# A change to a kernel

A Trainium2 kernel in raw Bass. Each change is traced through the code before it is run; then its result is given, and at the end why.

## The inputs

From the reference program:

~~~python
D_MODEL = 1024
BATCH = 1
SEQ = 128
DEPTH = 2
DEC_BATCH = 1
DEC_SEQ = 256
PAST_LEN = 128
GRID_W = 64
N_ATTN_LAYERS = (DEPTH + 1) // 2
N_FOURIER_LAYERS = DEPTH // 2
HEAD_DIM = 64
ATTN_WIDTH = D_MODEL // 2
N_HEADS = ATTN_WIDTH // HEAD_DIM
N_KV_HEADS = N_HEADS // 4
KV_GROUPS = N_HEADS // N_KV_HEADS
KV_WIDTH = N_KV_HEADS * HEAD_DIM
WINDOW = 128
Q_BLOCK = 128
POOL_WINDOWS = (2, 4, 8, 16)
POOL_GROUPS = len(POOL_WINDOWS)
POOL_WIDTH = D_MODEL // 2
POOL_GROUP_DIM = POOL_WIDTH // POOL_GROUPS
MIX_IN_A = ATTN_WIDTH + 2 * KV_WIDTH + POOL_WIDTH
MIX_OUT_A = ATTN_WIDTH + POOL_WIDTH
FOURIER_GROUPS = 4
FOURIER_WIDTH = D_MODEL
FOURIER_GROUP_DIM = FOURIER_WIDTH // FOURIER_GROUPS
N_EXPERT_GROUPS = 4
EXPERTS_PER_GROUP = 4
N_EXPERTS = N_EXPERT_GROUPS * EXPERTS_PER_GROUP
TOP_K = 2
D_EXPERT = D_MODEL // 2
ROPE_THETA = 10000.0
EPS = 1e-6
NEG = -1e30
kernel_name = "hybrid_dit_window_pool_fourier_hmoe_step"
~~~

The reference program's inputs, by name, type and shape:

~~~text
x_prompt: float32 [1, 128, 1024]
x_sample: float32 [1, 256, 1024]
cache_k: float32 [1, 1, 128, 2, 64]
cache_v: float32 [1, 1, 128, 2, 64]
c: float32 [1, 1024]
c_ctx: float32 [1024]
ada_w: float32 [2, 1024, 6144]
ada_b: float32 [2, 6144]
norm_mix: float32 [2, 1024]
norm_ffn: float32 [2, 1024]
a_w_in: float32 [1, 1024, 1280]
a_q_norm: float32 [1, 64]
a_k_norm: float32 [1, 64]
a_sink: float32 [1, 8]
pool_w: float32 [1, 4, 128, 128]
pool_scale: float32 [1, 512]
a_w_out: float32 [1, 1024, 1024]
f_w_in: float32 [1, 1024, 1024]
f_w_out: float32 [1, 1024, 1024]
router_g_w: float32 [2, 1024, 4]
router_g_b: float32 [2, 4]
router_e_w: float32 [2, 1024, 16]
router_e_b: float32 [2, 16]
moe_w1: float32 [2, 16, 1024, 512]
moe_w3: float32 [2, 16, 1024, 512]
moe_w2: float32 [2, 16, 512, 1024]
~~~

## The kernel

This version passes the check below. Parts that the changes do not touch are left out, as marked.

~~~python
from contextlib import ExitStack
import concourse.bass as bass
from concourse import mybir
import numpy as np
F32 = mybir.dt.float32
F32R = mybir.dt.float32r
BF16 = mybir.dt.bfloat16
I32 = mybir.dt.int32
ALU = mybir.AluOpType
ACT = mybir.ActivationFunctionType
AX = mybir.AxisListType
P = 128
D = 1024
KT = D // P
L = 2
SEQ = 128
DEC = 256
TOK = SEQ + DEC
NT = TOK // P
# ... lines 20 to 30 left out
NE = 16
NG = 4
EPG = 4
DE = 512
FC = DE // P
FG = 4
FD = D // FG
HALF = 512
BLK = 64
PAIRS = 2 * TOK
NPAIR = NE // 2
QUAD = 4 * BLK
NQUAD = NE // 4
NOV = (PAIRS - NE) // BLK
# ... lines 45 to 49 left out
NS = 6
SLOT = KT * HALF
ADA_C = 6 * D // HALF
W_IN_COLS = [256, 512, 512]
ADA = [(0, n) for n in range(10)] + [(1, n) for n in (0, 1, 2, 3, 6, 7, 8, 9)] + [(0, 10), (0, 11)] + \
      [(1, n) for n in (4, 5, 10, 11)]
GATE_CHUNKS = (4, 5, 10, 11)
MIX_GATE = [ADA.index((l, 4)) for l in range(L)]
LAST_GATE = [ADA.index((l, 10)) for l in range(L)]
# ... lines 59 to 142 left out
class Turns:
# ... lines 144 to 146 left out
        self.last = {}
        self.of = {}
    def fill(self, key, who, bank=None):
        if bank is None:
            bank = self.banks[self.at % len(self.banks)]
            self.at += 1
        self.filled += 1
        before = None
        if bank in self.last:
# ... lines 156 to 159 left out
        self.last[bank] = key
# ... lines 161 to 164 left out
    def add(self, key, who, bank=None):
# ... lines 166 to 169 left out
        self.last = {}
def plan():
# ... lines 172 to 187 left out
    def norm(s, *tiles, step=t.add):
        for t_ in tiles:
            for q in range(2):
                step(("norm", s, t_, q), "dve" if q else "act")
    def project(l):
        for hh in range(2):
# ... lines 194 to 219 left out
    norm(0, 0, 1, step=t.fill)
# ... lines 221 to 297 left out
def build(nc, x_prompt, x_sample, cache_k, cache_v, ada_w,
# ... lines 299 to 301 left out
    turn, marks = plan()
# ... lines 303 to 324 left out
    R_MIX, R_FFN, R_CCTX, R_C, R_PS = 0, L * KT, 2 * L * KT, 2 * L * KT + KT, 2 * L * KT + 2 * KT
# ... lines 326 to 328 left out
    with ctx:
# ... lines 330 to 343 left out
        ring = sb("ring", [P, NS, SLOT])
        x = sb("x", [P, NT, D])
        h = sb("h", [P, NT, D])
        T = sb("T", [P, KT, TOK])
        Z = sb("Z", [P, 7424])
        gate_b = sb("gate_b", [P, 2, D])
        special = sb("special", [P, max(N_ATT, N_FOUR)])
        cst = sb("cst", [P, N_CONST])
        before_bf, ones_bf = (sb(f"{k}_bf", [P, P], BF16)[:, :] for k in ("before", "ones"))
# ... lines 353 to 384 left out
        PL = hflat[:, 0:NH * TOK].rearrange("p (h n) -> p h n", h=NH)
# ... lines 386 to 412 left out
        aT = zone(2 * FC * BLK).rearrange("p (u k s) -> p u k s", u=2, k=FC)
# ... lines 414 to 418 left out
        gated_rows = xT[:, 1].rearrange("p k s -> p (k s)")[:, 0:D]
# ... lines 420 to 425 left out
        acc = T[:, :, :].rearrange("p k n -> p (k n)").rearrange("p (t n) -> p t n", t=NT)
# ... lines 427 to 450 left out
        eidf = rtile(NOV + 1)
        tri_p = rtile(NE, NE)
        cmp_j = tri_p[:, 0:NOV, :]
        assert rat[0] <= NH * P
        plan_i = sb("plan_i", [P, NOV + 1], I32)
        ys = sb("ys", [P, 2, D], F32R)
        Cs = sb("Cs", [P, 2, TOK], F32R)
        row_weight = sb("row_weight", [P, 2])
# ... lines 459 to 467 left out
        ident = con("ident")
        banks = [ctx.enter_context(nc.psum_tensor(f"bank{i}", [P, HALF], F32)) for i in range(8)]
        psU, psT = banks[0:2]
        psC = psU
# ... lines 472 to 478 stand in the diff
        x_in = [sem(f"x_in{t}") for t in range(NT)]
        special_in = sem("special_in")
        full = sem("full")
        act_emptied = sem("act_emptied")
        dve_emptied = sem("dve_emptied")
        emptied = {"act": act_emptied, "dve": dve_emptied}
# ... lines 485 to 487 left out
        h_low_out = sem("h_low_out")
# ... lines 489 to 500 left out
        x_ready = sem("x_ready")
# ... lines 502 to 504 left out
        plan_ready = sem("plan_ready")
        middle_out_done = sem("middle_out_done")
        sums_ready = sem("sums_ready")
        late_half = sem("late_half")
        out_done = sem("out_done")
        kv_out_done = sem("kv_out_done")
        steps = ("sel_ready",
# ... lines 512 to 518 left out
                 "act_cols",
                 "comb_full",
                 "comb_out",
                 "down_full",
                 "down_high",
                 "down_out",
                 "back_full",
                 "back_out")
        pairs = [{k: sem(f"{k}_{l}") for k in steps} for l in range(L)]
        overs = [{k: sem(f"over_{k}_{l}") for k in steps + ("weights", "done")} for l in range(L)]
        block = ctx.enter_context(nc.Block())
        def last_use(n):
            for l in range(L):
                q = n - n_exp[l]
                if 0 <= q < 3 * NE:
# ... lines 534 to 540 stand in the diff
            for first, keys in ((N_WIN, [("z", c, NT - 1) for c in range(len(W_IN_COLS))]),
                                (N_WOUT, [("out", 0, c, NT - 1) for c in range(2)]),
                                (N_FIN, [("uT", 4 * c + 3) for c in range(2)]),
                                (N_FOUT, [("out", 1, c, NT - 1) for c in range(2)])):
                if first <= n < first + len(keys):
                    return full, turn[keys[n - first]][1]
        def read_turn(n):
            return turn[("gate", n, 1) if ADA[n][1] in GATE_CHUNKS else ("adaT", n)]
        def stage_bank(key, e):
            bank, n, who, k, before = turn[key]
# ... lines 551 to 553 left out
            return banks[bank]
        taken = {"act": 0, "dve": 0}
        loads = {small_in: 0, params_in: 0}
        def small_load(e, dst, src, which):
            loads[which] += 16
            e.dma_start(dst, src).then_inc(which, 16)
        @block.sync
        def _(sp):
            def weights(n, src):
                if n >= NS:
                    sp.wait_ge(*last_use(n - NS))
                sp.dma_start(ring[:, n % NS, 0:src.shape[1]], src).then_inc(arrived[n % NS], 16)
            def parameters():
                for l in range(L):
                    small_load(sp, router_w[:, l, :, 0:NG], router_g_w[l].rearrange("(k p) n -> p k n", p=P), params_in)
                    small_load(sp, router_w[:, l, :, NG:NG + NE], router_e_w[l].rearrange("(k p) n -> p k n", p=P), params_in)
                    small_load(sp, router_b[:, l, 0:NG], router_g_b[l:l + 1, :].to_broadcast([P, NG]), params_in)
                    small_load(sp, router_b[:, l, NG:], router_e_b[l:l + 1, :].to_broadcast([P, NE]), params_in)
                small_load(sp, sink_in[:, :], a_sink[0:1, :].to_broadcast([P, NH]), params_in)
                small_load(sp, qk_gain[:, 0, :], a_q_norm[0:1, :].to_broadcast([P, HD]), params_in)
                small_load(sp, qk_gain[:, 1, :], a_k_norm[0:1, :].to_broadcast([P, HD]), params_in)
                small_load(sp, pool_ws[:, :, :], pool_w[0].rearrange("g c d -> c g d"), params_in)
                small_load(sp, ckT_in[:, :], cache_k[0, 0].rearrange("s h d -> s (h d)"), params_in)
                small_load(sp, cv[:, :], cache_v[0, 0].rearrange("s h d -> s (h d)"), params_in)
                sp.dma_start(special[:, 0:N_ATT], att_const).then_inc(special_in, 16)
            small_load(sp, rows[:, :], row_in[0:N_ROWS, :], small_in)
            small_load(sp, brows[:, :], row_in[N_ROWS:N_ROWS + N_BROWS, :], small_in)
            small_load(sp, cst[:, :], const, small_in)
            for n, src in enumerate(before0):
                weights(n, src)
                if n in (2, 3):
                    t = n - 1
                    sp.dma_start(x[:, t, :], x_sample[0, (t - 1) * P:t * P, :]).then_inc(x_in[t], 16)
                if n == NS - 1:
                    sp.wait_ge(zeroed, 1)
                    parameters()
            for l in range(L):
                n0, s, o = n_exp[l], pairs[l], overs[l]
                if l == 1:
                    for n, src in enumerate(before1):
                        weights(N_MIX1 + n, src)
                def expert(e, k, w):
                    n = n0 + k
                    sp.dma_start(ring[:, n % NS, :], w[l, bass.ds(e, 1), :, :].rearrange("a p n -> p (a n)"))\
                      .then_inc(arrived[n % NS], 16)
                items = [(0, moe_w1), (0, moe_w3), (1, moe_w1), (1, moe_w3), (0, moe_w2), (1, moe_w2)]
# ... lines 600 to 626 stand in the diff
                sp.dma_start(dst, x[:, i, :]).then_inc(out_done, 16)
            sp.wait_ge(out_done, 16 * NT)
            sp.wait_ge(kv_out_done, 32)
        @block.gpsimd
        def _(gp):
# ... lines 632 to 636 left out
            for l in range(L):
                for t in range(NT):
                    gp.wait_ge(act_emptied, turn[("tokens", l, t, 1)][3])
                    gp.tensor_tensor(h_low[:, t, :], h[:, t, :], h_high[t][:, :], ALU.subtract).then_inc(h_low_out, 1)
                last = turn[("tokens", l, NT - 1, 1)]
                gp.wait_ge(full, last[1])
                gp.memset(acc[:, :, :], 0.0).then_inc(zeroed, 1)
        @block.scalar
        def _(act):
            act.dma_start(x[:, 0, :], x_prompt[0]).then_inc(x_in[0], 16)
            def emptied_inc(ins):
                ins.then_inc(act_emptied, 1)
            def rms(s, t):
                if s == 0:
                    act.wait_ge(x_in[t], 16)
                else:
                    act.wait_ge(x_ready, NT * (s - 1) + t + 1)
                act.activation(h[:, t, :], x[:, t, :], ACT.Square, accum_out=stat[:, 0, t:t + 1])
                act.drain()
                act.activation(stat[:, 1, t:t + 1], stat[:, 0, t:t + 1], ACT.Sqrt, scale=1.0 / D, bias=con("eps"))\
                   .then_inc(rms_ready, 1)
            def ada_product(n):
# ... lines 659 to 661 left out
                emptied_inc(act.activation(ada_row[:, n % 2, :], b[:, :], ACT.Copy))
            def ada_read(n):
                l, cc = ADA[n]
                if cc in GATE_CHUNKS:
                    s = 2 * l + (cc >= 10)
                    if s > 0:
                        act.wait_ge(x_ready, NT * s)
# ... lines 669 to 677 left out
            def affine(s, t):
# ... lines 679 to 682 left out
                for k in range(4):
                    last = act.activation(T[:, k, t * P:(t + 1) * P], b[:, k * P:(k + 1) * P], ACT.Identity,
                                          scale=mcol[:, l, 3 * f + 1, k, c:c + 1], bias=mcol[:, l, 3 * f, k, c:c + 1])
# ... lines 686 to 732 left out
            act.wait_ge(dve_emptied, turn[("z", 1, 2)][3])
            act.wait_ge(act_emptied, turn[("z", 1, 1)][3])
            act.activation(sq[:, :, :], z[:, :, 0:QKW], ACT.Square).then_inc(qk_squares, 1)
            act.wait_ge(qk_sums, 1)
            act.activation(rsq, ssq, ACT.Sqrt, scale=1.0 / HD, bias=con("eps")).then_inc(qk_rms_ready, 1)
            for i in range(NT):
                z_copy(2, i)
            for g in range(NPG + 1):
                if g < NPG:
                    b = stage_bank(("pool", g), act)
                    if g >= 2:
                        act.wait_ge(full, turn[("pooled", g - 2)][1])
                    emptied_inc(act.activation(pooled[:, g % 2, :], b[:, 0:TOK], ACT.Copy))
                if g > 0:
                    b = stage_bank(("pooled", g - 1), act)
                    emptied_inc(act.activation(T[:, 4 + g - 1, :], b[:, 0:TOK], ACT.Identity,
                                               scale=colv[:, R_PS + g - 1:R_PS + g]))
# ... lines 750 to 775 left out
            def tokens(l, i):
                for hh in range(2):
                    b = stage_bank(("tokens", l, i, hh), act)
                    act.activation(h_high[i][:, HALF * hh:HALF * (hh + 1)], b[:, :], ACT.Copy)
                    emptied_inc(act.activation(h[:, i, HALF * hh:HALF * (hh + 1)], b[:, :], ACT.Copy))
            def moe(l):
                def up_copy(s, e, u):
                    act.wait_ge(s["up_full"], e + 1)
                    act.activation(up_s[:, u, :], psU[:, :], ACT.Copy).then_inc(s["up_out"], 1)
                def silu(s, e):
                    act.wait_ge(s["mid_full"], e + 1)
                    mid = psT[:, :].rearrange("p (k s) -> p k s", k=FC)
                    act.activation(sil, mid[:, :, 0:BLK], ACT.Silu).then_inc(s["silu_out"], 1)
                def comb_copy(s, p, b, w):
                    act.wait_ge(s["comb_full"], p + 1)
                    act.activation(weighted_rows[0:w, :], psC[0:w, 0:TOK], ACT.Copy, accum_out=row_weight[0:w, b:b + 1])
                    act.activation(Cs[0:w, b, :], psC[0:w, 0:TOK], ACT.Sign).then_inc(s["comb_out"], 1)
                def down_high(s, p, b, w):
                    act.wait_ge(s["down_full"], p + 1)
                    act.wait_ge(s["comb_out"], p + 1)
                    for hh in range(2):
                        last = act.activation(ys[0:w, 0, HALF * hh:HALF * (hh + 1)], psD[hh][0:w, :], ACT.Copy,
                                              scale=row_weight[0:w, b:b + 1])
                    last.then_inc(s["down_high"], 1)
                def pair(p, b):
                    for u in range(2):
# ... lines 802 to 815 stand in the diff
                    with act.Fori(0, NOV) as j:
                        with act.If(j < blocks):
                            up_copy(overs[l], j, 0)
# ... lines 819 to 824 stand in the diff
                    ada_product(20)
                    rms(2, 1)
                    affine(2, 0)
                    rms(2, 2)
# ... lines 829 to 833 left out
                    for g in range(FG):
                        b = stage_bank(("uT", 2 * g + 1), act)
                        emptied_inc(act.activation(uT[:, 2 * g + 1, :], b[:, 0:TOK], ACT.Copy))
                    for g in range(FG):
                        for i in range(NT):
                            if turn[("v", i, g)][2] == "act":
                                b = stage_bank(("v", i, g), act)
                                emptied_inc(act.activation(v[:, i, g, :], b[:, 0:VW], ACT.Copy))
                    middle = banks[turn["fM"][0]]
                    def middle_out(g):
                        act.wait_ge(dve_emptied, turn[("fT", 2 * g)][3])
                        return act.activation(T[0:1, 2 * g + 1, :], middle[32 * g:32 * g + 1, 0:TOK], ACT.Copy)\
                                  .then_inc(middle_out_done, 1)
                    for g in range(FG):
                        b = stage_bank(("fT", 2 * g + 1), act)
                        emptied_inc(act.activation(T[:, 2 * g + 1, :], b[:, 0:TOK], ACT.Copy))
# ... lines 850 to 857 left out
                emptied_inc(act.activation(lrow, b[:, 0:TOK], ACT.Copy))
                tokens(l, 1)
                tokens(l, 2)
                n = LAST_GATE[l]
# ... lines 862 to 868 left out
                if l == 0:
                    act.wait_ge(sums_ready, 1)
                    act.dma_start(special[:, 0:N_FOUR], four_const).then_inc(special_in, 16)
        @block.vector
        def _(dve):
            def settle():
                dve.drain()
            def emptied_inc(ins):
                ins.then_inc(dve_emptied, 1)
            def bc(ap, *shape):
                return ap.to_broadcast([P, *shape])
            def norm(s, t):
                dve.wait_ge(rms_ready, NT * s + t + 1)
                dve.reciprocal(stat[:, 0, t:t + 1], stat[:, 1, t:t + 1])
                settle()
                dve.tensor_scalar(h[:, t, :], x[:, t, :], stat[:, 0, t:t + 1], None, ALU.mult).then_inc(normed, 1)
# ... lines 885 to 893 left out
            def ada_read(n):
# ... lines 895 to 898 left out
                src = b[:, :].rearrange("p (s q r) -> p s r q", s=4, q=4)[:, :, 0:2, :]
                k0 = 4 * (cc % 2)
                emptied_inc(dve.tensor_reduce(mcol[:, l, cc // 2, k0:k0 + 4, :], src, AX.X, ALU.add))
                if cc in (3, 9):
# ... lines 903 to 911 left out
                    dve.scalar_tensor_tensor(sc, sc, 1.0, gain, ALU.add, ALU.mult).then_inc(affine_ready, 1)
# ... lines 913 to 916 left out
            def gated_add(l):
                dve.wait_ge(act_emptied, turn[("gate", MIX_GATE[l] + 1, 1)][3])
                for hh in range(2):
                    for i in range(NT):
                        b = stage_bank(("out", l, hh, i), dve)
                        cs = slice(HALF * hh, HALF * (hh + 1))
                        n = NT * hh + i
                        gated = scratch[:, HALF * (n % 2):HALF * (n % 2 + 1)]
# ... lines 925 to 927 left out
                        if hh == 1:
                            last.then_inc(x_ready, 1)
# ... lines 930 to 962 left out
            def route(l):
# ... lines 964 to 971 left out
                dve.tensor_tensor(dg, lg[:, :, 0:NG], bc(mg.unsqueeze(2), NT, NG), ALU.subtract).then_inc(g_shifted, 1)
# ... lines 973 to 983 left out
                dve.tensor_tensor(de, le, bc(ml.unsqueeze(2), NT, EPG), ALU.subtract).then_inc(g_shifted, 1)
# ... lines 985 to 1031 left out
                dve.scalar_tensor_tensor(off, ovb, float(BLK), con("shift"), ALU.mult, ALU.add)
# ... lines 1033 to 1035 left out
                dve.tensor_tensor(cmp_j, bc(incl.unsqueeze(1), NOV, NE), bc(con("jrow").unsqueeze(2), NOV, NE), ALU.is_le)
                dve.tensor_scalar(off, off, -float(BLK * NE), 1.0 / (BLK * NE), ALU.add, ALU.mult)
                settle()
                dve.tensor_tensor(p1, c12[:, 0, :], c12[:, 1, :], ALU.add)
                dve.tensor_tensor(ge, ge, bc(off.unsqueeze(1), NT, NE), ALU.mult)
                add_reduce(eidf[:, 0:NOV], cmp_j)
# ... lines 1042 to 1044 left out
                dve.tensor_scalar(eidf[:, 0:NOV], eidf[:, 0:NOV], float(NE - 1), None, ALU.min)
                settle()
                dve.tensor_tensor(p1, p1, pg, ALU.mult)
                dve.tensor_copy(plan_i[:, :], eidf).then_inc(plan_ready, 1)
                slots_of_tokens()
                dve.tensor_tensor(c12, c12, bc(p1.unsqueeze(1), 2, NT), ALU.mult)
                settle()
                weighted(pairs[l], QUAD)
            def moe(l):
# ... lines 1054 to 1058 left out
                def hidden(s, e, u):
                    dve.wait_ge(s["silu_out"], e + 1)
                    mid = psT[:, :].rearrange("p (k s) -> p k s", k=FC)
                    dve.tensor_tensor(aT[:, u], sil, mid[:, :, BLK:2 * BLK], ALU.mult).then_inc(s["act_cols"], 1)
                def down_low(s, p, b, w):
                    dve.wait_ge(s["down_high"], p + 1)
                    for hh in range(2):
                        cs = slice(HALF * hh, HALF * (hh + 1))
                        last = dve.scalar_tensor_tensor(ys[0:w, 1, cs], psD[hh][0:w, :], row_weight[0:w, b:b + 1],
                                                        ys[0:w, 0, cs], ALU.mult, ALU.subtract)
                    last.then_inc(s["down_out"], 1)
                def add_back(s, p, n0=0, n1=2 * NT, out=psB):
                    for n in range(n0, n1):
# ... lines 1072 to 1109 stand in the diff
                            settle()
                            weighted(o, BLK)
                            dve.wait_ge(o["gathered"], j + 1)
                            dve.tensor_copy(xT[:, 0, :, 0:BLK], psX[0][:, :].rearrange("p (k s) -> p k s", k=KT))\
                               .then_inc(o["x_cols"], 1)
                            hidden(o, j, 0)
# ... lines 1116 to 1141 stand in the diff
            dve.memset(Ms[:, NT, :], 0.0)
            b = stage_bank("rows", dve)
            dve.wait_ge(zeroed, 1)
            dve.tensor_copy(colv[:, :], b[:, 0:N_ROWS])
            dve.tensor_copy(bcol[:, :], b[:, P:P + N_BROWS])
            for k, r in enumerate((R_CCTX, R_C)):
                last = dve.tensor_copy(cond[:, :, k], b[:, 2 * P + r:2 * P + r + KT])
            emptied_inc(last)
            norm(0, 0)
            ada(0, 2)
            norm(0, 1)
            ada(2, 4)
            affine(0, 0)
            norm(0, 2)
            affine(0, 1)
            for cc in range(len(W_IN_COLS)):
                for i in range(NT):
                    if turn[("z", cc, i)][2] == "dve":
# ... lines 1160 to 1174 left out
            dve.tensor_tensor(zq, zq, bc(rq, NT, NQK, HD), ALU.mult)
            settle()
            for i in range(NT):
                dve.tensor_tensor(qk[:, i, 0:AW].rearrange("p (c k d) -> p k c d", k=NKV, d=HD),
                                  z[:, i, 0:AW].rearrange("p (k c d) -> p k c d", k=NKV, d=HD),
                                  bc(qk_gain[:, 0, :].unsqueeze(1).unsqueeze(1), NKV, NH // NKV, HD), ALU.mult)
# ... lines 1181 to 1202 left out
            def scores(i, half):
# ... lines 1204 to 1224 left out
                dve.tensor_tensor(es, sink[:, a:e], mx, ALU.subtract).then_inc(p_max, 1)
# ... lines 1226 to 1271 left out
            def halves_apart(key, g, out, op0, op1):
                b = stage_bank((key, 2 * g), dve)
                dve.wait_ge(act_emptied, turn[(key, 2 * g + 1)][3])
# ... lines 1275 to 1290 left out
        def _(pe):
            def begin(key):
                bank, n, who, k, before = turn[key]
# ... lines 1294 to 1296 left out
            def done_by(*keys):
                for key in keys:
                    pe.wait_ge(emptied[turn[key][2]], turn[key][3])
            def item(n, w=HALF):
                pe.wait_ge(arrived[n % NS], 16 * (n // NS + 1))
                return ring[:, n % NS, 0:KT * w].rearrange("p (k n) -> p k n", k=KT)
            def ada_product(n):
# ... lines 1304 to 1306 left out
                gate = cc in GATE_CHUNKS
# ... lines 1308 to 1336 left out
            def norm(s, *tiles):
                for t in tiles:
                    pe.wait_ge(normed, NT * s + t + 1)
                    for q in range(2):
                        b = begin(("norm", s, t, q))
                        for k in range(4):
                            j = 4 * q + k
                            last = pe.transpose(b[:, k * P:(k + 1) * P], h[:, t, j * P:(j + 1) * P], ident)
                        last.then_inc(full, 1)
# ... lines 1346 to 1373 left out
            def route(l):
                pe.wait_ge(params_in, loads[params_in])
                logits = begin(("logits", l))
                for t in range(NT):
# ... lines 1378 to 1380 left out
                    for k in range(KT):
                        q = k % 4
                        cs = slice(t * P, (t + 1) * P)
# ... lines 1384 to 1407 left out
            def moe(l):
                s, o = pairs[l], overs[l]
                n0 = n_exp[l]
                pe.wait_ge(act_emptied, marks[l]["act"])
# ... lines 1412 to 1427 left out
                def up(s, b, s0, w1, w3):
                    for k in range(KT):
                        for q, w in enumerate((w1, w3)):
                            last = pe.matmul(psU[BLK * q:BLK * (q + 1), :], xT[:, b, k, s0:s0 + BLK], w[:, k, :],
                                             start=(k == 0), stop=(k == KT - 1), skip_group_check=True)
                    last.then_inc(s["up_full"], 1)
                def middle(s, u):
                    for k in range(FC):
                        last = pe.transpose(psT[:, k * P:(k + 1) * P], up_s[:, u, k * P:(k + 1) * P], ident)
                    last.then_inc(s["mid_full"], 1)
                def combine_rows(s, s0, w):
                    for t in range(NT):
                        last = pe.transpose(psC[0:w, t * P:(t + 1) * P], CT[:, t, s0:s0 + w], ident)
# ... lines 1441 to 1453 stand in the diff
                    q, half, b = p // 2, p % 2, p % 2
                    first, last, late = p == 0, p == NPAIR - 1, p >= NPAIR - 2
                    taken = (p - 2) * (2 * NT)
                    def weights(k, kk):
                        n = n0 + 6 * p + k
                        pe.wait_ge(arrived[n % NS], 16 * (n // NS + 1))
                        return ring[:, n % NS, :].rearrange("p (k n) -> p k n", k=kk)
                    def backs(n0, n1):
# ... lines 1462 to 1467 stand in the diff
                                if n == 2:
                                    pe.wait_ge(s["x_cols"], 4 * (q + 1) + 2 * half + 2)
                                if n == 4:
# ... lines 1471 to 1477 stand in the diff
                                pe.wait_ge(s["x_cols"], 4 * (q + 1))
                            if p > 0:
                                pe.wait_ge(s["comb_out"], p)
                            if p >= 2:
                                pe.wait_ge(s["back_out"], taken + 5)
                        else:
                            pe.wait_ge(s["up_out"], p * 2 + 1)
                        up(s, q % 2, 2 * BLK * half + BLK * u, weights(2 * u, KT), weights(2 * u + 1, KT))
# ... lines 1486 to 1492 stand in the diff
                            gather_step(4 * (q + 1) + 2 * half + u)
                        pe.wait_ge(s["up_out"], p * 2 + u + 1)
                        if u == 1 or p > 0:
                            pe.wait_ge(s["act_cols"], p * 2 + u)
                        if u == 0 and p >= 2:
                            pe.wait_ge(s["back_out"], taken + 6)
                        middle(s, u)
                    if half == 0:
                        pe.wait_ge(s["weighted"], q + 1)
                    combine_rows(s, 2 * BLK * half, 2 * BLK)
                    if p > 0:
                        pe.wait_ge(s["down_out"], p)
# ... lines 1505 to 1538 stand in the diff
                            middle(o, 0)
                            combine_rows(o, 0, BLK)
                            pe.wait_ge(o["act_cols"], j + 1)
                            for n in range(2 * FC):
                                done = down(n // 2, n % 2, ow[2:])
                            done.then_inc(o["down_full"], 1)
                            pe.wait_ge(o["comb_out"], j + 1)
# ... lines 1546 to 1559 stand in the diff
            pe.transpose(b[:, 0:N_ROWS], rows[:, :], ident[0:N_ROWS, 0:N_ROWS])
            pe.transpose(b[:, P:P + N_BROWS], brows[:, :], ident[0:N_BROWS, 0:N_BROWS])
            pe.transpose(b[:, 2 * P:2 * P + N_ROWS], rows_silu[:, :], ident[0:N_ROWS, 0:N_ROWS]).then_inc(full, 1)
            done_by("rows")
# ... lines 1564 to 1567 left out
            norm(0, 0, 1)
# ... lines 1569 to 1571 left out
            for cc in range(len(W_IN_COLS)):
                wd = W_IN_COLS[cc]
                w = item(N_WIN + cc, wd)
                for i in range(NT):
                    normed_cols(0, i)
                    b = begin(("z", cc, i))
                    for k in range(KT):
                        last = pe.matmul(b[:, 0:wd], T[:, k, i * P:(i + 1) * P], w[:, k, :], start=(k == 0), stop=(k == KT - 1))
                    last.then_inc(full, 1)
                    if (cc, i) == (0, 0):
                        norm(0, 2)
# ... lines 1583 to 1590 left out
            for g in range(NPG):
                b = begin(("pool", g))
                cs = slice(U0 + g * P, U0 + (g + 1) * P)
                pe.matmul(b[:, 0:SEQ], z[:, 0, cs], att("band_ctx")[:, g * P:(g + 1) * P], start=True, stop=True)
                bl = att("band_lat").rearrange("p (g s t) -> p g s t", g=NPG, s=2)
                for q in range(2):
                    last = pe.matmul(b[:, SEQ:TOK], z[:, 1 + q, cs], bl[:, g, q, :], start=(q == 0), stop=(q == 1))
# ... lines 1598 to 1725 left out
NAMES = ["x_prompt", "x_sample", "cache_k", "cache_v", "c", "c_ctx", "ada_w", "ada_b", "norm_mix",
         "norm_ffn", "a_w_in", "a_q_norm", "a_k_norm", "a_sink", "pool_w", "pool_scale", "a_w_out",
         "f_w_in", "f_w_out", "router_g_w", "router_g_b", "router_e_w", "router_e_b", "moe_w1",
         "moe_w3", "moe_w2"]
def kernel(**inputs):
# ... lines 1731 to 1733 left out
    arrays, args = {}, []
    for name in NAMES:
        arrays[name] = np.ascontiguousarray(inputs[name])
    heads = arrays["a_w_out"][:, 0:AW].reshape(1, NKV, NH // NKV, HD, D).transpose(0, 2, 1, 3, 4)
    arrays["a_w_out"] = np.concatenate([heads.reshape(1, AW, D), arrays["a_w_out"][:, AW:]], 1)
    arrays["f_w_in"] = np.ascontiguousarray(arrays["f_w_in"][:, :, slot_order(FEATURE_SLOTS)])
    arrays["f_w_out"] = np.ascontiguousarray(arrays["f_w_out"][:, slot_order(FREQ_SLOTS), :])
    def by_partition(w, widths):
        k = w.shape[-2] // P
        out, at = [], 0
        for n in widths:
            b = w[..., at:at + n].reshape(*w.shape[:-2], k, P, n)
            out.append(np.ascontiguousarray(np.swapaxes(b, -3, -2)).reshape(*w.shape[:-2], P, k * n))
            at += n
        return out
    arrays["ada_w"] = np.stack(by_partition(arrays["ada_w"], [HALF] * ADA_C), 1)
# ... lines 1750 to 1757 stand in the diff
                          ("four_const", fourier_columns())):
        arrays[name] = np.concatenate([np.asarray(v, np.float32) for v in columns.values()], 1)
    for name, a in arrays.items():
        args.append(nc.dram_tensor(f"in_{name}", a.shape, F32, kind="ExternalInput").ap())
    outs = {"y_prompt": (1, SEQ, D), "y_sample": (1, DEC, D),
            "new_cache_k": (1, 1, SEQ, NKV, HD), "new_cache_v": (1, 1, SEQ, NKV, HD)}
    for name, shape in outs.items():
        args.append(nc.dram_tensor(name, shape, F32, kind="ExternalOutput").ap())
    build(nc, *args)
    got = run_bass_kernel_spmd(nc, [{f"in_{k}": a for k, a in arrays.items()}], core_ids=[0]).results[0]
    return tuple(got[name] for name in outs)
~~~

## The check

Each version is built for the chip and then run in the instruction-level simulator with its race detector on. The run must end, and the outputs must be finite and agree with the reference within bounds. A version can fail by a data race, a semaphore race, a deadlock, NaN or inf, wrong values, a read of memory that it has not written, or a refusal by the build. The simulator fills memory that was never written with NaN and refuses most reads of bytes that still belong to an earlier tile.

## Change 1, to the kernel above

~~~diff
--- before.py
+++ after.py
@@ -472,7 +472,7 @@
         psX, psD, psK = banks[2:4], banks[4:6], banks[6:8]
         psB = [*psK, *psX, psU, psT]
         psB_last = [*psK, *psX, *psK]
-        psB_end = [*psK, *psD, *psK]
+        psB_end = [*psK, psD[0], *psK, psD[1]]
         arrived = [sem(f"arrived{i}") for i in range(NS)]
         small_in = sem("small_in")
         params_in = sem("params_in")
@@ -534,7 +534,7 @@
                     p, m = q // 6, q % 6
                     if m < 4:
                         return pairs[l]["up_full"], 2 * p + m // 2 + 1
-                    return pairs[l]["down_full"], p + 1
+                    return pairs[l]["down_full"], p + 1 + (p == NPAIR - 1)
             for m in range(len(ADA)):
                 if ada_at(m) == n:
                     return full, turn[("ada", m)][1]
@@ -600,27 +600,31 @@
                 for k, (u, w) in enumerate(items):
                     sp.wait_ge(*last_use(n0 + k - NS))
                     expert(u, k, w)
-                for p in range(1, NPAIR):
-                    for k, (u, w) in enumerate(items[:5] if p == NPAIR - 1 else items):
+                for p in range(1, NPAIR - 1):
+                    for k, (u, w) in enumerate(items):
                         sp.wait_ge(*last_use(n0 + 6 * p + k - NS))
                         expert(2 * p + u, 6 * p + k, w)
+                sp.wait_ge(plan_ready, l + 1)
+                blocks = sp.value_load(plan_i[0:1, NOV:NOV + 1], min_val=0, max_val=NOV)
+                with sp.If(blocks > 0):
+                    with sp.Fori(0, NOV) as j:
+                        with sp.If(j < blocks):
+                            sp.wait_ge(s["down_full"], NPAIR - 1)
+                            sp.wait_ge(o["done"], j + 1)
+                            ex = sp.value_load(plan_i[0:1, bass.ds(j, 1)], min_val=0, max_val=NE - 1)
+                            for m, w in enumerate((moe_w1, moe_w3, moe_w2)):
+                                sp.dma_start(ring[:, m, :], w[l, bass.ds(ex, 1), :, :].rearrange("a p n -> p (a n)"))\
+                                  .then_inc(o["weights"], 16)
+                    sp.wait_ge(o["done"], blocks + 1)
+                p = NPAIR - 1
+                for k, (u, w) in enumerate(items[:5]):
+                    sp.wait_ge(*last_use(n0 + 6 * p + k - NS))
+                    expert(2 * p + u, 6 * p + k, w)
                 last = n0 + 6 * NPAIR - 1
                 sp.wait_ge(*last_use(last - NS))
                 src, dst = moe_w2[l, NE - 1], ring[:, last % NS, :]
                 sp.dma_start(dst[:, 0:SLOT // 2], src[:, 0:SLOT // 2]).then_inc(arrived[last % NS], 16)
                 sp.dma_start(dst[:, SLOT // 2:], src[:, SLOT // 2:]).then_inc(late_half, 16)
-                sp.wait_ge(plan_ready, l + 1)
-                blocks = sp.value_load(plan_i[0:1, NOV:NOV + 1], min_val=0, max_val=NOV)
-                with sp.If(blocks > 0):
-                    with sp.Fori(0, NOV) as j:
-                        with sp.If(j < blocks):
-                            sp.wait_ge(s["down_full"], NPAIR)
-                            sp.wait_ge(o["done"], j + 1)
-                            ex = sp.value_load(plan_i[0:1, bass.ds(j, 1)], min_val=0, max_val=NE - 1)
-                            for m, w in enumerate((moe_w1, moe_w3, moe_w2)):
-                                sp.dma_start(ring[:, m, :], w[l, bass.ds(ex, 1), :, :].rearrange("a p n -> p (a n)"))\
-                                  .then_inc(o["weights"], 16)
-                sp.wait_ge(o["done"], blocks + 1)
             for i in range(NT):
                 sp.wait_ge(x_ready, 3 * NT + i + 1)
                 dst = y_prompt[0] if i == 0 else y_sample[0, (i - 1) * P:i * P, :]
@@ -802,14 +806,14 @@
                         up_copy(pairs[l], p * 2 + u, u)
                         silu(pairs[l], p * 2 + u)
                     comb_copy(pairs[l], p, b, 2 * BLK)
-                    down_high(pairs[l], p, b, 2 * BLK)
+                    if p < NPAIR - 1:
+                        down_high(pairs[l], p, b, 2 * BLK)
                 for step in range(4):
                     act.wait_ge(pairs[l]["gathered"], step + 1)
                     act.activation(xT[:, 0, 2 * step:2 * step + 2, :], psX[step % 2][:, :].rearrange("p (k s) -> p k s", k=2),
                                    ACT.Copy).then_inc(pairs[l]["x_cols"], 1)
-                with act.Fori(0, NPAIR // 2) as i:
-                    for b in range(2):
-                        pair(i * 2 + b, b)
+                for p in range(NPAIR - 1):
+                    pair(p, p % 2)
                 act.wait_ge(plan_ready, l + 1)
                 blocks = act.value_load(plan_i[0:1, NOV:NOV + 1], min_val=0, max_val=NOV)
                 with act.If(blocks > 0):
@@ -819,6 +823,11 @@
                             silu(overs[l], j)
                             comb_copy(overs[l], j, 0, BLK)
                             down_high(overs[l], j, 0, BLK)
+                pair(NPAIR - 1, 1)
+                for hh in range(2):
+                    act.wait_ge(pairs[l]["down_full"], NPAIR + hh)
+                    act.activation(ys[:, 0, HALF * hh:HALF * (hh + 1)], psD[hh][:, :], ACT.Copy,
+                                   scale=row_weight[:, 1:2]).then_inc(pairs[l]["down_high"], 1)
             for l in range(L):
                 if l == 1:
                     rms(2, 0)
@@ -1072,38 +1081,67 @@
                         dve.wait_ge(s["back_full"], p * (2 * NT) + (n + 1))
                         a = acc[:, n // 2, HALF * (n % 2):HALF * (n % 2 + 1)]
                         dve.tensor_tensor(a, a, out[n][:, :], ALU.add).then_inc(s["back_out"], 1)
+                def gated_sums():
+                    dve.wait_ge(act_emptied, turn[("gate", LAST_GATE[l] + 1, 1)][3])
+                    for i in range(NT):
+                        dve.tensor_tensor(acc[:, i, :], acc[:, i, :], gate_b[:, min(i, 1), :], ALU.mult)
+                    settle()
+                    for i in range(NT):
+                        dve.tensor_tensor(x[:, i, :], x[:, i, :], acc[:, i, :], ALU.add)
+                    settle()
+                def last_low(hh):
+                    cs = slice(HALF * hh, HALF * (hh + 1))
+                    dve.wait_ge(s["down_high"], NPAIR + hh)
+                    dve.scalar_tensor_tensor(ys[:, 1, cs], psD[hh][:, :], row_weight[:, 1:2], ys[:, 0, cs],
+                                             ALU.mult, ALU.subtract).then_inc(s["down_out"], 1)
+                def last_back(j):
+                    i, hh = j % NT, j // NT
+                    cs = slice(HALF * hh, HALF * (hh + 1))
+                    dve.wait_ge(s["back_full"], (NPAIR - 1) * 2 * NT + j + 1)
+                    gated = gated_rows[:, HALF * (j % 2):HALF * (j % 2 + 1)]
+                    dve.tensor_tensor(gated, psB_end[j][:, :], gate_b[:, min(i, 1), cs], ALU.mult)\
+                       .then_inc(s["back_out"], 1)
+                    settle()
+                    ins = dve.tensor_tensor(x[:, i, cs], x[:, i, cs], gated, ALU.add)
+                    if hh:
+                        ins.then_inc(x_ready, 1)
+                        if l == 0 and i > 0:
+                            norm(2, i - 1)
                 def pair(s, p, b):
                     q, half = p // 2, p % 2
-                    if p > 0:
+                    if 0 < p < NPAIR - 1:
                         down_low(s, p - 1, 1 - b, 2 * BLK)
                     if half == 0 and q + 1 < NQUAD:
                         one_hot(s, QUAD)
                         settle()
-                    late = p >= NPAIR - 2
+                    late = p == NPAIR - 2
                     for u in range(2):
-                        if late:
+                        if p == NPAIR - 1:
+                            if u == 0:
+                                add_back(s, p - 1, 0, 2 * NT, psB_last)
+                        elif late:
                             add_back(s, p - 1, NT * u, NT * (u + 1), psB_last)
                         else:
                             gather_out(s, 4 * (q + 1) + 2 * half + u)
                         hidden(s, p * 2 + u, u)
+                        if p == NPAIR - 1 and u == 0:
+                            gated_sums()
                     if half == 1 and q + 1 < NQUAD:
                         dve.wait_ge(s["comb_full"], p + 1)
                         weighted(s, QUAD)
-                    if p > 0 and not late:
+                    if 0 < p < NPAIR - 2:
                         add_back(s, p - 1)
                 s, o = pairs[l], overs[l]
                 dve.wait_ge(zeroed, l + 2)
                 dve.wait_ge(s["gathered"], 4)
-                for p in range(NPAIR):
+                for p in range(NPAIR - 1):
                     pair(s, p, p % 2)
-                last = NPAIR - 1
-                down_low(s, last, 1, 2 * BLK)
+                down_low(s, NPAIR - 2, 0, 2 * BLK)
                 dve.wait_ge(plan_ready, l + 1)
                 dve.sem_inc(o["done"], 1)
                 blocks = dve.value_load(plan_i[0:1, NOV:NOV + 1], min_val=0, max_val=NOV)
                 with dve.If(blocks > 0):
                     add_back(o, 0, out=3 * psK)
-                    dve.memset(Cs[:, 1, :].bitcast(F32), 0.0)
                     with dve.Fori(0, NOV) as j:
                         with dve.If(j < blocks):
                             one_hot(o, BLK)
@@ -1116,26 +1154,15 @@
                             down_low(o, j, 0, BLK)
                             add_back(o, j + 1, out=3 * psK)
                             dve.drain().then_inc(o["done"], 1)
+                    dve.memset(Cs[:, 0, :].bitcast(F32), 0.0)
                 dve.drain().then_inc(sums_ready, 1)
-                dve.wait_ge(act_emptied, turn[("gate", LAST_GATE[l] + 1, 1)][3])
-                for i in range(NT):
-                    dve.tensor_tensor(acc[:, i, :], acc[:, i, :], gate_b[:, min(i, 1), :], ALU.mult)
-                settle()
-                for i in range(NT):
-                    dve.tensor_tensor(x[:, i, :], x[:, i, :], acc[:, i, :], ALU.add)
-                settle()
-                for n in range(2 * NT):
-                    i, cs = n // 2, slice(HALF * (n % 2), HALF * (n % 2 + 1))
-                    dve.wait_ge(s["back_full"], last * 2 * NT + n + 1)
-                    gated = gated_rows[:, HALF * (n % 2):HALF * (n % 2 + 1)]
-                    dve.tensor_tensor(gated, psB_end[n][:, :], gate_b[:, min(i, 1), cs], ALU.mult)\
-                       .then_inc(s["back_out"], 1)
-                    settle()
-                    ins = dve.tensor_tensor(x[:, i, cs], x[:, i, cs], gated, ALU.add)
-                    if n % 2:
-                        ins.then_inc(x_ready, 1)
-                        if l == 0 and i > 0:
-                            norm(2, i - 1)
+                pair(s, NPAIR - 1, 1)
+                last_low(0)
+                last_back(0)
+                last_back(1)
+                last_low(1)
+                for j in range(2, 2 * NT):
+                    last_back(j)
             dve.wait_ge(small_in, loads[small_in])
             dve.tensor_copy(before_bf, con("before"))
             dve.tensor_copy(ones_bf, con("ones"))
@@ -1441,13 +1468,13 @@
                     last.then_inc(s["comb_full"], 1)
                 def down(k, hh, ws):
                     for u, w2 in enumerate(ws):
-                        last = pe.matmul(psD[hh][BLK * u:BLK * (u + 1), :], aT[:, u, k, :], w2[:, k, HALF * hh:HALF * (hh + 1)],
+                        last = pe.matmul(psD[hh][BLK * u:BLK * (u + 1), :], aT[:, u, k, :], w2[:, FC * hh + k, :],
                                          start=(k == 0), stop=(k == FC - 1), skip_group_check=True)
                     return last
-                def back(s, n, b, w, out):
+                def back(s, n, b, w, bank):
                     t, hh = n // 2, n % 2
                     for part in range(2):
-                        last = pe.matmul(out[n][:, :], Cs[0:w, b, t * P:(t + 1) * P],
+                        last = pe.matmul(bank[:, :], Cs[0:w, b, t * P:(t + 1) * P],
                                          ys[0:w, part, HALF * hh:HALF * (hh + 1)], start=(part == 0), stop=(part == 1))
                     last.then_inc(s["back_full"], 1)
                 def pair(p):
@@ -1462,6 +1489,8 @@
                         for n in range(n0, n1):
                             if n == 0:
                                 pe.wait_ge(s["down_out"], p)
+                            if n == 0 and last:
+                                pe.wait_ge(sums_ready, l + 1)
                             if late and n >= 4:
                                 pe.wait_ge(s["back_out"], taken + 2 * NT + n - 3)
                             if not late:
@@ -1471,7 +1500,7 @@
                                     pe.wait_ge(s["comb_out"], p + 1)
                                 if n == 5:
                                     pe.wait_ge(s["act_cols"], p * 2 + 2)
-                            back(s, n, 1 - b, 2 * BLK, psB_last if late else psB)
+                            back(s, n, 1 - b, 2 * BLK, (psB_last if late else psB)[n])
                     for u in range(2):
                         if u == 0:
                             if half == 0:
@@ -1486,7 +1515,10 @@
                         if late:
                             if u == 0 and p >= 2:
                                 pe.wait_ge(s["back_out"], taken + 2 * NT)
-                            backs(NT * u, NT * (u + 1))
+                            if not last:
+                                backs(NT * u, NT * (u + 1))
+                            elif u == 0:
+                                backs(0, 2 * NT)
                         else:
                             if u == 0 and p >= 2:
                                 pe.wait_ge(s["back_out"], taken + 4)
@@ -1505,34 +1537,52 @@
                         if not late:
                             backs(0, 2 * NT)
                     pe.wait_ge(s["act_cols"], p * 2 + 2)
-                    ws = (weights(4, FC), weights(5, FC))
-                    for n in range(2 * FC):
-                        if last and n == FC:
-                            pe.wait_ge(late_half, 16 * (l + 1))
-                        done = down(n // 2, n % 2, ws)
+                    ws = (weights(4, 2 * FC), weights(5, 2 * FC))
+                    if not last:
+                        for n in range(2 * FC):
+                            done = down(n // 2, n % 2, ws)
+                        done.then_inc(s["down_full"], 1)
+                        return
+                    def last_backs(hh):
+                        pe.wait_ge(s["down_out"], NPAIR + hh)
+                        for t in range(NT):
+                            j = NT * hh + t
+                            if j >= 3 and j < 5:
+                                pe.wait_ge(s["back_out"], (NPAIR - 1) * 2 * NT + j - 2)
+                            back(s, 2 * t + hh, 1, 2 * BLK, psB_end[j])
+                    pe.wait_ge(s["comb_out"], NPAIR)
+                    for k in range(FC):
+                        done = down(k, 0, ws)
                     done.then_inc(s["down_full"], 1)
-                pe.wait_ge(h_low_out, NT * (l + 1))
+                    pe.wait_ge(late_half, 16 * (l + 1))
+                    for k in range(FC):
+                        if k == 2:
+                            last_backs(0)
+                        done = down(k, 1, ws)
+                    done.then_inc(s["down_full"], 1)
+                    last_backs(1)
                 for n in range(4):
                     gather_step(n)
-                for p in range(NPAIR):
+                for p in range(NPAIR - 1):
                     pair(p)
                 pe.wait_ge(plan_ready, l + 1)
                 blocks = pe.value_load(plan_i[0:1, NOV:NOV + 1], min_val=0, max_val=NOV)
                 with pe.If(blocks > 0):
-                    pe.wait_ge(s["comb_out"], NPAIR)
-                    pe.wait_ge(s["down_out"], NPAIR)
-                    pe.wait_ge(s["back_out"], (NPAIR - 1) * 2 * NT)
+                    pe.wait_ge(s["comb_out"], NPAIR - 1)
+                    pe.wait_ge(s["down_out"], NPAIR - 1)
+                    pe.wait_ge(s["back_out"], (NPAIR - 2) * 2 * NT)
+                    pe.wait_ge(s["act_cols"], 2 * NPAIR - 2)
                     for n in range(2 * NT):
                         if n >= 2:
                             pe.wait_ge(o["back_out"], n - 1)
-                        back(o, n, 1, 2 * BLK, 3 * psK)
+                        back(o, n, 0, 2 * BLK, psK[n % 2])
                     with pe.Fori(0, NOV) as j:
                         with pe.If(j < blocks):
                             pe.wait_ge(o["sel_ready"], j + 1)
                             gather(o, psX[0], 0, KT, BLK)
                             pe.wait_ge(o["x_cols"], j + 1)
                             pe.wait_ge(o["weights"], j * 48 + 48)
-                            ow = [ring[:, m, :].rearrange("p (k n) -> p k n", k=KT if m < 2 else FC) for m in range(3)]
+                            ow = [ring[:, m, :].rearrange("p (k n) -> p k n", k=KT) for m in range(3)]
                             up(o, 0, 0, ow[0], ow[1])
                             pe.wait_ge(o["weighted"], j + 1)
                             pe.wait_ge(o["up_out"], j + 1)
@@ -1546,14 +1596,8 @@
                             pe.wait_ge(o["down_out"], j + 1)
                             for n in range(2 * NT):
                                 pe.wait_ge(o["back_out"], j * (2 * NT) + (2 * NT + n - 1))
-                                back(o, n, 0, BLK, 3 * psK)
-                pe.wait_ge(sums_ready, l + 1)
-                pe.wait_ge(s["comb_out"], NPAIR)
-                pe.wait_ge(s["down_out"], NPAIR)
-                for n in range(2 * NT):
-                    if n >= 4:
-                        pe.wait_ge(s["back_out"], (NPAIR - 1) * 2 * NT + n - 3)
-                    back(s, n, 1, 2 * BLK, psB_end)
+                                back(o, n, 0, BLK, psK[n % 2])
+                pair(NPAIR - 1)
             pe.wait_ge(small_in, loads[small_in])
             pe.wait_ge(cond_rows, 1)
             b = begin("rows")
@@ -1750,8 +1794,8 @@
     arrays["a_w_in"] = np.concatenate(by_partition(arrays["a_w_in"][0], W_IN_COLS), 1)
     for name in ("a_w_out", "f_w_in", "f_w_out"):
         arrays[name] = np.stack(by_partition(arrays[name][0], [HALF, HALF]))
-    for name, n in (("moe_w1", DE), ("moe_w3", DE), ("moe_w2", D)):
-        arrays[name] = by_partition(arrays[name], [n])[0]
+    for name, widths in (("moe_w1", [DE]), ("moe_w3", [DE]), ("moe_w2", [HALF, HALF])):
+        arrays[name] = np.concatenate(by_partition(arrays[name], widths), -1)
     arrays["rows"] = np.concatenate([arrays.pop(name).reshape(-1, P) for name in
                                      ("norm_mix", "norm_ffn", "c_ctx", "c", "pool_scale", "ada_b")])
     for name, columns in (("const", constant_columns()), ("att_const", attention_columns()),
~~~

### Trace

1. Hunks in order.
- `psB_end` becomes K0, K1, D0, K0, K1, D1.
- `last_use`: for the w2 items of pair 7 it now gives `down_full` 9.
- SP: overflow loads move before pair 7's loads; they wait `down_full` 7.
- ACT: pairs 0..6, then overflow, then pair 7 with two half `down_high` steps.
- DVE: `gated_sums`, `last_low`, `last_back`; overflow follows pair 6; `Cs[:, 0]` is zeroed.
- PE: w2 indexed `FC * hh + k`; `back` takes a bank; `sums_ready` wait in `backs`; split last down; `pe.wait_ge(h_low_out, NT * (l + 1))` removed; overflow before `pair(NPAIR - 1)`.
- Host: w2 packed as two 512-column halves.

2. w2 layout. Halves give `P, k * n` with k=4, n=512, concatenated: chunk index 4*hh+k of 8. `weights(4, 2 * FC)` views 8 chunks of 512, and the overflow view uses KT=8. `SLOT // 2` = 2048 elements is exactly half 0. `down(k, 0)` for expert 15 reads only half 0, and `late_half` is waited before `down(k, 1)`. The indices match.

3. Ring. Pair 7 items n0+42..46 replace n0+36..40, with waits up_full 13, 14 and down_full 7; all are reached by PE before overflow. Overflow overwrites slots 0..2 after `down_full` 7 and `done` j+1. SP then waits `done` blocks+1 before pair 7's loads, so slots 0..2 are no longer read by the last overflow block. With blocks=0 the If is skipped on each engine and no SP wait is needed. `down_full` totals 7+2=9, so the next layer's wait on 9 is reachable.

4. Can the last pair deadlock? `down_high`: 7 whole pairs, then 8 and 9. `last_low(0)` waits 8 and gives `down_out` 8; `last_low(1)` waits 9 and gives 9. PE `last_backs(0)` waits 8, `last_backs(1)` waits 9. ACT waits `down_full` 8 and 9. PE issues j=0,1,2 without a `back_out` wait, then finishes half 1 and gives 9, so DVE's `last_low(1)` after `last_back(1)` is served. `back_full` values 43..48 follow j=0..5. The counts close.

5. Banks at the end. j=0 and 1 write K0 and K1, last used by `psB_last` n=4,5. DVE adds all six in pair 7, u=0, before `hidden`, and PE has waited `act_cols` 16. j=2 writes D0 after `down_out` 8, which follows both the ACT and DVE reads of D0. j=3 waits `back_out` 43, j=4 waits 44. j=5 uses D1 after `down_out` 9. `last_backs(0)` falls inside D1's accumulation but touches K0, K1, D0 only, so D1's written bits are not cleared: `first_mm` clears the one bank it writes, as the Trainium skill says under PSUM.

6. Pair 7's backs of pair 6: `taken` = 30. PE waits `back_out` 36, then `down_out` 7 and `sums_ready` l+1; n=4,5 wait 37 and 38. DVE's `add_back(s, 6, 0, 6, psB_last)` waits `back_full` 37..42. These meet. `gated_sums` runs after those adds, so acc is complete when multiplied.

7. Does overflow sharing b=0 with pair 6 destroy anything? PE issues all six `back(o, n, 0, 128, ...)` before overflow's combine and down. ACT overwrites `Cs[0:64, 0]` only after `comb_full`, raised by a later PE instruction; matmuls complete in program order. `ys` is rewritten only after the later `down_full`. Pair 6 is thus in acc already, and the memset of `Cs[:, 0]` makes the later pair-6 backs add 0 times finite ys. `dve.drain().then_inc(sums_ready, 1)` stands between memset and those reads. Pair 7 itself uses `xT[:, 1]`, which overflow's `xT[:, 0, :, 0:BLK]` leaves alone, and CT columns 128..255, while overflow combines columns 0..63. The body of `weighted` is left out.

8. Gate wait moved into pair 7: DVE waits for `turn[("gate", LAST_GATE[l] + 1, 1)]` before hidden u=1. Whether ACT produces that before its `moe` call lies in left-out lines 862 to 868, so no verdict is drawn from it.

9. Removed PE wait. Before, PE waited `h_low_out` ≥ 3(l+1) ahead of `for n in range(4): gather_step(n)`. The writer is GpSimd: `gp.tensor_tensor(h_low[:, t, :], h[:, t, :], h_high[t][:, :], ALU.subtract).then_inc(h_low_out, 1)`, three tiles per layer. No added line waits on `h_low_out`. The split of h into `h_high` and `h_low` feeds the gather matmuls, whose body is in 1412 to 1427.

10. Does another wait order it? PE enters with `pe.wait_ge(act_emptied, marks[l]["act"])`. ACT's token copies raise `act_emptied`; GpSimd itself waits for that same semaphore and only then starts subtracting. So the mark orders PE after ACT, not after GpSimd. `zeroed` l+2 does follow the subtracts on GpSimd, but its visible consumer is `dve.wait_ge(zeroed, l + 2)` in DVE's moe, immediately followed by `dve.wait_ge(s["gathered"], 4)`. It therefore precedes only pair work, whereas gather steps 0..3 need selections made earlier, before that wait. `plan_ready` comes from DVE's route, with no GpSimd wait printed. No printed edge leads from the subtract to PE's first gathers.

11. Consequence. For l=0, steps 0..3 may read `h_low` while tiles 0..2 are still to be written; for l=1 likewise. The reverse direction, PE finishing layer 0's gathers before GpSimd writes layer 1, runs through the later token chain. In time, routing on DVE is long, so the values may well be right on the simulated schedule. The access pair is unordered all the same, which the race detector reports. The new count chains gave no fault.

12. Weighing. The ring, bank and semaphore rearrangement closes by counts. The gate dependence is unseen. The one removed wait with no visible replacement is `h_low_out`, met at the first gather of layer 0, before any new code for the last pair. A left-out wait inside the gather would rescue it, but none is printed. Expected: a data race on `h_low` between GpSimd's subtract and PE's gather.

Verdict before the run: it fails with a data race (chance of passing: 12 in 100).

### Result

The version failed with a data race.

~~~text
RaceCondition: Single-core race (core 0)
READ(h_low_79) without proper synchronization with prior op WRITE(h_low_79) which is Pool instruction #10, but this READ is only synchronized with Pool instructions through #6.
Prior Instruction I-488 :  PL TensorTensor wait:S[act_emptied]>=73 out=[dt.float32r@h_low_79_set:[[3072, 128], [1, 1024]]] in=[dt.float32@h_51_set:[[3072, 128], [1, 1024]], dt.float32r@h_high0_80_set:[[1024, 128], [1, 1024]]] op=AluOpType.subtract  update:S[h_low_out]++1
Current Instruction I-3502 :  PE Matmult out=[dt.float32@bank2_set:[[512, 128], [1, 256]]] in=[dt.float32r@Sel_83_set:[[768, 128], [1, 256]], dt.float32r@h_low_79_set:[[3072, 128], [1, 128]]] start_tensor_calc=False stop_tensor_calc=False tile_size=(128, 128) tile_position=(0, 0) 
~~~

## Trying a fix

Steps 9 to 11 found it: the Pool subtract that increments `h_low_out`, instruction #10, is unordered with PE's read of `h_low` into bank2 (`psX[0]`), synchronized only through #6. A repair can put the removed wait back ahead of `gather_step(n)`, the first reader.

~~~diff
--- before.py
+++ after.py
@@ -1562,4 +1562,5 @@
                     done.then_inc(s["down_full"], 1)
                     last_backs(1)
+                pe.wait_ge(h_low_out, NT * (l + 1))
                 for n in range(4):
                     gather_step(n)
~~~

GpSimd makes three increments per layer, so the count `NT * (l + 1)` covers every tile, and PE's program order carries it to all later gathers, overflow included. GpSimd waits only on token copies made earlier, so no new deadlock arises. The risk is a second fault behind the first: an unseen gate wait, or layer 1's first norm bank meeting DVE's late read of `psD[1]`. The printed counts close, so passing is likely. Chance of passing: 85 in 100.

The patched version failed with a data race.

~~~text
RaceCondition: Single-core race (core 0)
READ(T_52) without proper synchronization with prior op WRITE(T_52) which is DVE instruction #343, but this READ is only synchronized with DVE instructions through #342.
Prior Instruction I-2001 : DVE TensorTensor wait:S[back_full_0]>=39 out=[dt.float32@T_52_set+1024:[[3072, 128], [1, 512]]] in=[dt.float32@T_52_set+1024:[[3072, 128], [1, 512]], dt.float32@bank2_set:[[512, 128], [1, 512]]] op=AluOpType.add  update:S[back_out_0]++1
Current Instruction I-2012 : DVE TensorTensor out=[dt.float32@T_52_set+1024:[[3072, 128], [1, 1024]]] in=[dt.float32@T_52_set+1024:[[3072, 128], [1, 1024]], dt.float32@gate_b_54_set+1024:[[2048, 128], [1, 1024]]] op=AluOpType.mult 
~~~

### A second try, on top of the first

The first fault is gone; another that it hid now shows. The prior op, DVE #343, waits `back_full_0` 39: `add_back(s, p - 1, 0, 2 * NT, psB_last)` at n=2, which adds into `acc` (in `T`) at offset 1024. The current multiply is that of `gated_sums` for i=1. PE's backs n=4 and 5 wait for `back_out` 37 and 38, so DVE's waits for `back_full` 41 and 42 order only adds n=0 and 1, which agrees with #342. Adds n=2 to 5 are unordered. Formerly `dve.drain().then_inc(sums_ready, 1)` stood between these adds and the multiplies; the change put `gated_sums` into pair 7, behind new adds. A drain is needed before the first multiply. Inside `gated_sums` it serves its only call and covers all four adds.

~~~diff
--- before.py
+++ after.py
@@ -1084,4 +1084,5 @@
                 def gated_sums():
                     dve.wait_ge(act_emptied, turn[("gate", LAST_GATE[l] + 1, 1)][3])
+                    settle()
                     for i in range(NT):
                         dve.tensor_tensor(acc[:, i, :], acc[:, i, :], gate_b[:, min(i, 1), :], ALU.mult)
~~~

`settle()` drains every earlier DVE add before `acc` is multiplied; the existing drains already part the multiplies, the sums into `x` and the adds in `last_back`. It changes no semaphore count and waits for nothing outside DVE, so no deadlock comes with it. What remains is a further hidden fault: `norm(2, 0)` runs while `psD[1]` is still to be read for j=5, and the first bank of layer 1 is in left-out lines. Passing is likely. Chance of passing: 80 in 100.

The patched version passed the check.

The passing run confirms the restored wait and the drain together; the second message shows the wait alone did not suffice. The patched version was not run on a chip. Both cure: they give up the removal of `h_low_out`'s wait and DVE's undrained step into `gated_sums`, no more. In the first forecast, "GpSimd waits only on token copies made earlier" is false: it also has `gp.wait_ge(full, last[1])`. In the second try, "behind new adds" is false: pair 7 held these six adds before the change too, in two calls; the drain on `sums_ready` moved from after pair 7 to before it, and the multiplies moved into pair 7. Its "A drain is needed before the first multiply" asks too much: adds n=0 and 1 were ordered, so the multiply for i=1 is the first that lacked an order.

## Why change 1 failed

The first rule is that a read on one engine of what another wrote needs a wait that follows the write's completion. The Trainium skill's overview states that engines run in parallel and synchronize only through semaphores. Before the change, the wait just ahead of `gather_step(n)` gave that order. On a chip, a gather that ran ahead would multiply stale or half-written `h_low`; whether timing would expose it was not run.

The second run adds a rule within one engine: program order alone does not order a DVE read after an earlier DVE write. A drain, or a semaphore wait from which the write's completion follows, must stand between them. Before the change the drain on `sums_ready` protected the multiplies of `acc`. It still comes before `gated_sums`, but pair 7, with its six adds into `acc`, now comes after it, so it no longer covers them.

The trace in hindsight. Steps 9 and 10 decided the first fault, and the message confirms the pair. Step 6's "so acc is complete when multiplied" is false: it counted semaphores between PE and DVE and took DVE's program order for completion. Step 11's "The new count chains gave no fault" held for the counts but missed this race, and step 12's weighing named only the first.

The Trainium skill says the pipeline flush after each VectorE op does not make a same-engine read-after-write safe, but also that one intervening op removed the stale read it measured. Later adds and `hidden` stand between here, so whether a chip would show the second fault was not run; the race detector reports the order as missing.

Steps 8, 9 and 10 rested partly on left-out lines. The first result settles the missing wait in the gather body. In the passing run of the patched version the gate wait of step 8 caused no deadlock.

To carry over. When a diff that reorders a section also deletes a semaphore wait, find the access whose completion it signalled and the first access that relied on it, and check that a remaining order, direct or through another engine, leads from that completion to the later access, not merely from the event that starts the earlier one. When work moves past a drain on its own engine, check again what that drain still covers.
